# A change to a kernel

A Trainium2 kernel in Tile for eight cores. Each change is traced through the code before it is run; then its result is given, and at the end why.

## The inputs

From the reference program:

~~~python
D_MODEL = 1024
BATCH = 1
SEQ = 1024
DEPTH = 1
GRID_W = 64
NA_HEAD_DIM = 64
NA_WIDTH = D_MODEL // 2
NA_HEADS = NA_WIDTH // NA_HEAD_DIM
NA_WIN_ROWS = 8
NA_WIN_COLS = 16
LRU_WIDTH = D_MODEL // 2
LRU_BLOCKS = 8
LRU_BLOCK_W = LRU_WIDTH // LRU_BLOCKS
LRU_C = 8.0
CONV_W = 4
FNET_WIDTH = D_MODEL // 2
FNET_GROUPS = 4
FNET_GROUP_W = FNET_WIDTH // FNET_GROUPS
N_BRANCH = 3
IN_COLS = 3 * NA_WIDTH + 2 * LRU_WIDTH + FNET_WIDTH
N_EXPERTS = 32
N_EXPERT_GROUPS = 8
EXPERTS_PER_GROUP = N_EXPERTS // N_EXPERT_GROUPS
TOP_K = 2
D_EXPERT = D_MODEL // 2
MOE_BLOCK = 128
EPS = 1e-6
kernel_name = "hybrid_na_rglru_fnet_moe_encoder"
_drawn_inputs = setup_float32
def setup_float32(seed: int = 0) -> dict:
    key = jax.random.key(0)
    ks = jax.random.split(key, 32)
    L, D = DEPTH, D_MODEL
    f32 = jnp.float32
    def nrm(k, shape, fan_in, s=1.0):
        return jax.random.normal(k, shape, f32) * (s * fan_in ** -0.5)
    def small(k, shape, s=0.02):
        return jax.random.normal(k, shape, f32) * s
    u_lam = jax.random.uniform(ks[16], (L, 2, LRU_WIDTH), f32, minval=0.9, maxval=0.999)
    a_lam = u_lam ** (1.0 / LRU_C)
    lru_lambda = jnp.log(a_lam) - jnp.log1p(-a_lam)
    return {
        "x": jax.random.normal(ks[0], (BATCH, SEQ, D), f32),
        "c": jax.random.normal(ks[1], (BATCH, D), f32),
        "ada_w": nrm(ks[2], (L, D, 6 * D), D, 0.5),
        "ada_b": small(ks[3], (L, 6 * D)),
        "norm_mix_g": 1.0 + small(ks[4], (L, D), 0.05),
        "norm_ffn_g": 1.0 + small(ks[5], (L, D), 0.05),
        "w_in": nrm(ks[6], (L, D, IN_COLS), D),
        "w_branch_gate": nrm(ks[7], (L, D, N_BRANCH * D), D),
        "b_branch_gate": small(ks[8], (L, N_BRANCH * D)),
        "na_rpb": small(ks[9], (L, NA_HEADS, 2 * NA_WIN_ROWS - 1, 2 * NA_WIN_COLS - 1), 0.1),
        "lru_conv_w": nrm(ks[10], (L, CONV_W, LRU_WIDTH), CONV_W),
        "lru_conv_b": small(ks[11], (L, LRU_WIDTH)),
        "lru_w_r": nrm(ks[12], (L, 2, LRU_BLOCKS, LRU_BLOCK_W, LRU_BLOCK_W), LRU_BLOCK_W),
        "lru_b_r": small(ks[13], (L, 2, LRU_WIDTH)),
        "lru_w_i": nrm(ks[14], (L, 2, LRU_BLOCKS, LRU_BLOCK_W, LRU_BLOCK_W), LRU_BLOCK_W),
        "lru_b_i": small(ks[15], (L, 2, LRU_WIDTH)),
        "lru_lambda": lru_lambda,
        "w_proj_na": nrm(ks[17], (L, NA_WIDTH, D), NA_WIDTH),
        "w_proj_lru": nrm(ks[18], (L, LRU_WIDTH, D), LRU_WIDTH),
        "w_proj_fnet": nrm(ks[19], (L, FNET_WIDTH, D), FNET_WIDTH),
        "w_out": nrm(ks[20], (L, D, D), D),
        "w_router": nrm(ks[21], (D, N_EXPERTS), D),
        "router_bias": small(ks[22], (N_EXPERTS,), 0.01),
        "w_exp_gate": nrm(ks[23], (L, N_EXPERTS, D, D_EXPERT), D),
        "w_exp_up": nrm(ks[24], (L, N_EXPERTS, D, D_EXPERT), D),
        "w_exp_down": nrm(ks[25], (L, N_EXPERTS, D_EXPERT, D), D_EXPERT),
        "final_g": 1.0 + small(ks[26], (D,), 0.05),
    }
def setup_float32(seed=0):
    import zlib
    import numpy as np
    out = dict(_drawn_inputs(seed))
    spreads = {}
    factors = {'b_branch_gate': 5.615, 'na_rpb': 7.632, 'lru_b_r': 29.321, 'lru_b_i': 8.0}
    for name, (base, spread) in spreads.items():
        noise = np.random.default_rng([zlib.crc32(name.encode()), seed]).standard_normal(out[name].shape)
        drawn = base * np.exp(spread * noise) if base else spread * noise
        out[name] = __import__('jax').numpy.asarray(drawn.astype(out[name].dtype))
    for name, factor in factors.items():
        out[name] = (out[name] * factor).astype(out[name].dtype)
    return out
def setup_inputs():
    return {k: jnp.asarray(v).astype(jnp.bfloat16) for k, v in setup_float32(0).items()}
~~~

## The kernel

This version passes the check below. Parts that the changes do not touch are left out, as marked.

~~~python
import numpy as np
import ml_dtypes
import concourse.bass as bass
from concourse import mybir
from concourse.kernels.custom_comms.mesh import (
    tile_mesh_allgather_device,
    tile_mesh_alltoall_device,
    tile_mesh_reducescatter_device,
)
BF = mybir.dt.bfloat16
F32 = mybir.dt.float32
I32 = mybir.dt.int32
U32 = mybir.dt.uint32
ALU = mybir.AluOpType
AF = mybir.ActivationFunctionType
AX = mybir.AxisListType
GRP = [list(range(8))]
ALL = ("core_a", "core_b", "hbm")
NEG = -1e30
_TAP = None
def tap(nc, name, ap):
    if _TAP is not None:
        _TAP(nc, name, ap)
def input_shard_spec():
    return {
        "ada_w": (None, None, ALL),
# ... lines 27 to 35 left out
    }
def _consts():
    bf = ml_dtypes.bfloat16
    c = {}
# ... lines 40 to 67 left out
    misc = np.zeros((128, 640))
# ... lines 69 to 82 left out
def kernel(tc, ins, outs):
    nc = tc.nc
    out = outs[0]
    pid = nc.sync.partition_id()
    K = {k: nc.inline_tensor(v, name="cst_" + k) for k, v in _consts().items()}
    V, S, T, G = nc.vector, nc.scalar, nc.tensor, nc.gpsimd
    queue = []
    def load(o, i, depth=3):
        d = nc.sync.dma_start(out=o, in_=i)
        queue.append(d)
        if len(queue) > depth:
            tc.add_manual_dep(
                d.ins, queue[-1 - depth].ins.name,
                mybir.DependencyInfo(mybir.DependencyClass.Sync, mybir.DependencyReason.DATA),
                reason="paced loads")
        return d
    with tc.sbuf_pool(name="persist", bufs=1) as P, \
         tc.psum_pool(name="ps", bufs=1) as PS, \
         tc.tile_pool(name="dr", bufs=1, space=bass.MemoryType.DRAM) as DR:
        def pa(name, shape=None, dt=F32):
            return PS.tile(shape or [128, 512], dt, tag="a", bufs=4, name=name)
        def pb(name):
            return PS.tile([128, 2, 512], F32, tag="b", bufs=2, name=name)
        u2d = DR.tile([1024, 1024], BF, name="u2d")
        ypart = DR.tile([1024, 1024], BF, name="ypart")
        wg = P.tile([128, 4, 8, 512], BF, name="wg")
        wu = P.tile([128, 4, 8, 512], BF, name="wu")
        wd = P.tile([128, 4, 4, 1024], BF, name="wd")
        wgf = wg[:].rearrange("p j k f -> p (j k f)")
        wuf = wu[:].rearrange("p j k f -> p (j k f)")
# ... lines 113 to 115 left out
        junks = (wgf[:, 14336:15360], wgf[:, 15360:16384])
        uT = wuf[:, 0:8192].rearrange("p (k t) -> p k t", k=8)
# ... lines 118 to 120 left out
        win = wdf[:, 8192:10752].rearrange("p (k f) -> p k f", k=8)
        wbg = wdf[:, 10752:13824].rearrange("p (k i f) -> p k i f", k=8, i=3)
        wvz = wdf[:, 13824:15360].rearrange("p (k f) -> p k f", k=8)
        wfn = wdf[:, 15360:16384].rearrange("p (k f) -> p k f", k=8)
        eps = P.tile([128, 1], F32, name="eps")
        V.memset(eps[:], 1e-6)
        prow1 = P.tile([14, 128], BF, name="prow1")
        load(prow1[0:8, :], ins["c"][0].rearrange("(k p) -> k p", p=128), 9)
        load(prow1[8:14, :], ins["ada_b"][0].rearrange("(k p) -> k p", p=128), 9)
        ident = P.tile([128, 128], BF, name="ident")
        load(ident[:], K["ident"][:, :], 9)
# ... lines 132 to 137 left out
        misc = P.tile([128, 640], BF, name="misc")
        ltri, ones, iota, iota64 = misc[:, 0:128], misc[:, 128:256], misc[:, 256:384], misc[:, 512:640]
        prow2 = P.tile([27, 128], BF, name="prow2")
        G.dma_start(out=prow2[0:8, :], in_=ins["norm_mix_g"][0].rearrange("(k p) -> k p", p=128))
        G.dma_start(out=prow2[8:16, :], in_=ins["norm_ffn_g"][0].rearrange("(k p) -> k p", p=128))
        G.dma_start(out=prow2[19:23, :].rearrange("r (h f) -> r h f", h=2), in_=ins["lru_conv_w"][0].unsqueeze(1).to_broadcast([4, 2, 64]))
        G.dma_start(out=prow2[23:24, :].rearrange("r (h f) -> r h f", h=2), in_=ins["lru_conv_b"][0:1, :].unsqueeze(1).to_broadcast([1, 2, 64]))
        G.dma_start(out=prow2[24:25, :].rearrange("r (h f) -> r h f", h=2), in_=ins["lru_b_r"][0:1])
        G.dma_start(out=prow2[25:26, :].rearrange("r (h f) -> r h f", h=2), in_=ins["lru_b_i"][0:1])
        G.dma_start(out=prow2[26:27, :].rearrange("r (h f) -> r h f", h=2), in_=ins["lru_lambda"][0:1])
        M_ = tc.tile_pool(name="mid", bufs=1)
        M = M_.__enter__()
        wpr = M.tile([128, 3, 4, 1024], BF, name="wpr")
        wout = M.tile([128, 8, 1024], BF, name="wout")
        rg = M.tile([128, 8, 3, 128], BF, name="rg")
        r3 = M.tile([128, 3, 4, 128], BF, name="r3")
        L_ = tc.tile_pool(name="lru", bufs=1)
        L = L_.__enter__()
        bd = L.tile([31, 127], BF, name="bd")
        G.dma_start(out=bd[:], in_=K["bd"][:, :])
        rpb = L.tile([15, 31], BF, name="rpb")
        G.dma_start(out=rpb[:], in_=ins["na_rpb"][0, 0])
        wmask = L.tile([64, 64], BF, name="wmask")
        G.dma_start(out=wmask[:], in_=K["wmask"][:, :])
        dmask = L.tile([128, 128], BF, name="dmask")
        G.dma_start(out=dmask[:], in_=K["dmask"][:, :])
        wri = L.tile([128, 2, 128], BF, name="wri")
# ... lines 165 to 169 left out
        csw = L.tile([128, 128], BF, name="csw")
# ... lines 171 to 174 left out
        for i, base in enumerate((0, 1536, 512, 2048, 1024)):
            load(win[:, :, 64 * i:64 * i + 64], wv[:, :, bass.ds(pid * 64 + base, 64)], 5)
        load(prow2[16:19, :], ins["b_branch_gate"][0].rearrange("(k c) -> k c", k=3)[:, bass.ds(pid * 128, 128)], 5)
        load(misc[:], K["misc"][:, :], 5)
        for k, src in ((ct, "ct"), (stt, "stt")):
            for i in range(2):
# ... lines 181 to 186 left out
        xo = P.tile([128, 1024], BF, name="xo")
# ... lines 188 to 190 left out
        wrt = P.tile([128, 8, 32], BF, name="wrt")
        load(wrt[:], ins["w_router"].rearrange("(k p) f -> p k f", p=128))
        rbias = P.tile([128, 32], BF, name="rbias")
        load(rbias[:], ins["router_bias"][:].unsqueeze(0).to_broadcast([128, 32]))
        rvb = P.tile([128, 8, 2, 3, 2], BF, name="rvb")
        for b in range(2):
            load(rvb[:, :, b, 2, :], K["rv"][:, :, :], 5)
        fing = P.tile([128, 1024], BF, name="fing")
# ... lines 199 to 201 left out
        pc1 = P.tile([128, 14], F32, name="pc1")
        V.tensor_copy(pc1[:], pcp[:, 0:14])
        cth = P.tile([128, 8], F32, name="cth")
# ... lines 205 to 207 left out
        cs2 = P.tile([128, 8, 2], BF, name="cs2")
# ... lines 209 to 214 left out
        mod = P.tile([128, 6], F32, name="mod")
        V.tensor_reduce(mod[:], mp[:, 0:12].rearrange("p (m t) -> p m t", t=2), AX.X, ALU.add)
        V.tensor_tensor(mod[:], mod[:], pc1[:, 8:14], ALU.add)
        modg = P.tile([128, 48], F32, name="modg")
        tile_mesh_allgather_device(tc, modg[:].rearrange("p (r m) -> p r m", r=8), mod[:], "R p f -> S p R f", replica_groups=GRP)
        pcp2 = pa("pcp2", [128, 64], BF)
        T.transpose(pcp2[:, 0:27], prow2[:], ident[0:27, 0:27])
        pc = P.tile([128, 27], F32, name="pc")
        V.tensor_copy(pc[:], pcp2[:, 0:27])
        gmix, gffn, bbg = pc[:, 0:8], pc[:, 8:16], pc[:, 16:19]
        gsm = P.tile([128, 8], F32, name="gsm")
        V.scalar_tensor_tensor(gsm[:], modg[:, 8:16], 1.0, gmix, ALU.add, ALU.mult)
        shm = modg[:, 0:8]
        ss = P.tile([128, 8], F32, name="ss")
        rst = P.tile([128, 8], F32, name="rst")
        for r in range(8):
            if r % 2 == 0:
                S.activation(junks[0], x[:, r], AF.Square, accum_out=ss[:, r:r + 1])
            else:
                V.scalar_tensor_tensor(junks[1], x[:, r], 1.0, x[:, r], ALU.mult, ALU.mult, accum_out=ss[:, r:r + 1])
            S.activation(rst[:, r:r + 1], ss[:, r:r + 1], AF.Sqrt, scale=1.0 / 1024, bias=eps[:])
            V.reciprocal(rst[:, r:r + 1], rst[:, r:r + 1])
            V.tensor_scalar(x[:, r], x[:, r], rst[:, r:r + 1], None, ALU.mult)
            tp = pa("tp", [128, 1024], BF)
            for k in range(8):
                T.transpose(tp[:, 128 * k:128 * k + 128], x[:, r, 128 * k:128 * k + 128], ident[:])
            dst = uT[:, :, 128 * r:128 * r + 128]
            if r % 2 == 0:
                V.tensor_copy(dst, tp[:].rearrange("p (k t) -> p k t", k=8))
            else:
                S.copy(dst, tp[:].rearrange("p (k t) -> p k t", k=8))
        for hf in range(2):
            for k in range(8):
                us = uT[:, k, 512 * hf:512 * hf + 512]
                V.tensor_scalar(us, us, gsm[:, k:k + 1], shm[:, k:k + 1], ALU.mult, ALU.add)
        qx = L.tile([128, 1028], BF, name="qx")
        V.memset(qx[:, 0:2], 0.0)
        V.memset(qx[:, 1026:1028], 0.0)
        kz = L.tile([128, 1024], BF, name="kz")
        G.memset(kz[64:128, :], 0.0)
        gy = L.tile([128, 1024], BF, name="gy")
        for hf in range(2):
            for b in range(2):
                pp = pa("pp")
                for k in range(8):
                    T.matmul(pp[:], lhsT=win[:, k, 128 * b:128 * b + 128], rhs=uT[:, k, 512 * hf:512 * hf + 512], start=(k == 0), stop=(k == 7))
                if b == 0:
                    V.tensor_scalar(qx[0:64, 2 + 512 * hf:514 + 512 * hf], pp[0:64, :], 0.125, None, ALU.mult)
                    S.copy(qx[64:128, 2 + 512 * hf:514 + 512 * hf], pp[64:128, :])
                else:
                    V.tensor_copy(kz[0:64, 512 * hf:512 * hf + 512], pp[0:64, :])
                    S.activation(gy[64:128, 512 * hf:512 * hf + 512], pp[64:128, :], AF.Gelu_apprx_tanh)
        wft = wgf[:, 8192:9216].rearrange("p (k f) -> p k f", k=8)
        tp = pa("tp", [128, 1024], BF)
        for k in range(8):
            T.transpose(tp[:, 128 * k:128 * k + 128], wfn[:, k, :], ident[:])
        V.tensor_copy(wgf[:, 8192:9216], tp[:])
        for h2 in range(2):
            wp = pa("wp")
            for k in range(4):
                T.matmul(wp[:, 128 * k:128 * k + 128], lhsT=wft[:, 4 * h2 + k, :], rhs=csw[:], start=True, stop=True)
            V.tensor_copy(wvz[:, 4 * h2:4 * h2 + 4, 64:192], wp[:].rearrange("p (k f) -> p k f", k=4))
        V.tensor_copy(wvz[:, :, 0:64], win[:, :, 256:320])
        rpp = pa("rpp", [128, 64], BF)
        T.transpose(rpp[0:31, 0:15], rpb[:], ident[0:15, 0:15])
        rpt = L.tile([31, 15], BF, name="rpt")
# ... lines 281 to 284 left out
        g = L.tile([128, 14, 64], BF, name="g")
# ... lines 286 to 291 left out
        gm = L.tile([128, 9, 64], BF, name="gm")
# ... lines 293 to 295 left out
        dj = L.tile([128, 4, 128], BF, name="dj")
        for j in range(4):
            G.tensor_scalar(dj[:, j], dmask[:], pc[:, 19 + j:20 + j], None, ALU.mult)
        bri = L.tile([128, 2], F32, name="bri")
        V.tensor_scalar(bri[:], pc[:, 24:26], 0.5, None, ALU.mult)
        sp = L.tile([128, 4], F32, name="sp")
# ... lines 302 to 309 left out
        xc = L.tile([128, 1024], BF, name="xc")
        for hf in range(2):
# ... lines 312 to 320 left out
        for gi, dst in enumerate((thr, thi)):
# ... lines 322 to 325 left out
        S.activation(a, thr, AF.Exp, scale=sp[:, 2:3], bias=sp[:, 2:3])
        S.activation(tn, thr, AF.Tanh, scale=sp[:, 3:4], bias=sp[:, 3:4])
# ... lines 328 to 333 left out
        yl = L.tile([128, 1024], BF, name="yl")
# ... lines 335 to 339 left out
        def branch_in(i, src):
            d = DR.tile([512, 128], BF, name="rd%d" % i)
            tile_mesh_alltoall_device(tc, d[:], src.rearrange("p (s f) -> p s f", s=8), "R p S f -> S (R p) f", replica_groups=GRP)
            G.dma_start(out=r3[:, i], in_=d[:].rearrange("(k p) t -> p k t", p=128))
        branch_in(1, yl[64:128, :])
        v = L.tile([128, 8, 64], BF, name="v")
        zz = L.tile([128, 8, 4, 64], BF, name="zz")
        for t in range(8):
            pv = pa("pv")
            for k in range(8):
                T.matmul(pv[:, 0:192], lhsT=uT[:, k, 128 * t:128 * t + 128], rhs=wvz[:, k, :], start=(k == 0), stop=(k == 7))
            S.copy(v[:, t], pv[:, 0:64])
            V.tensor_copy(zz[:, t, 0:2, :], pv[:, 64:128].unsqueeze(1).to_broadcast([128, 2, 64]))
            V.tensor_scalar(zz[:, t, 2, :], pv[:, 128:192], -1.0, None, ALU.mult)
            S.copy(zz[:, t, 3, :], pv[:, 128:192])
        gt = L.tile([128, 8, 3, 128], BF, name="gt")
        bbh = L.tile([128, 3], F32, name="bbh")
        V.tensor_scalar(bbh[:], bbg, 0.5, None, ALU.mult)
        def gates(i, hf):
            pp = pa("pp")
            for k in range(8):
                T.matmul(pp[:], lhsT=wbg[:, k, i, :], rhs=uT[:, k, 512 * hf:512 * hf + 512], start=(k == 0), stop=(k == 7))
            S.activation(gt[:, 4 * hf:4 * hf + 4, i, :], pp[:].rearrange("p (s t) -> p s t", s=4), AF.Tanh, scale=0.5, bias=bbh[:, i:i + 1])
        def attend(j):
            mid = 2 <= j <= 5
            kb = 128 * (j - 2) if mid else (0 if j < 2 else 512)
            nk = 576 if mid else 512
            bias = gm[:] if mid else g[:, {0: 6, 1: 4, 6: 2, 7: 0}[j]:{0: 14, 1: 12, 6: 10, 7: 8}[j], :]
            bias = bias.rearrange("p r c -> p (r c)")
            sp_ = pb("sp_")
            spf = sp_[:].rearrange("p a f -> p (a f)")
            for o, n in ((0, 512), (512, 64))[:2 if mid else 1]:
                T.matmul(spf[:, o:o + n], lhsT=qx[:, 2 + 128 * j:130 + 128 * j], rhs=kz[:, kb + o:kb + o + n], start=True, stop=False)
                T.matmul(spf[:, o:o + n], lhsT=ident[:], rhs=bias[:, o:o + n], start=False, stop=True)
            nm = L.tile([128, 3], F32, tag="nm", bufs=3, name="nm")
            V.tensor_reduce(nm[:, 0:1], spf[:, 0:nk], AX.X, ALU.max, negate=True)
            pe = L.tile([128, 576], BF, tag="pe", bufs=3, name="pe")
            S.activation(pe[:, 0:nk], spf[:, 0:nk], AF.Exp, bias=nm[:, 0:1], accum_out=nm[:, 1:2])
            V.reciprocal(nm[:, 2:3], nm[:, 1:2])
            V.tensor_scalar(pe[:, 0:nk], pe[:, 0:nk], nm[:, 2:3], None, ALU.mult)
            pt_ = pa("pt_", [128, 1024], BF)
            for b in range(4):
                T.transpose(pt_[:, 128 * b:128 * b + 128], pe[:, 128 * b:128 * b + 128], ident[:])
            if mid:
                T.transpose(pt_[0:64, 512:640], pe[:, 512:576], ident[:])
            pt = L.tile([128, 640], BF, tag="pt", bufs=3, name="pt")
            V.tensor_copy(pt[:, 0:512], pt_[:, 0:512])
            if mid:
                S.copy(pt[0:64, 512:640], pt_[0:64, 512:640])
            po = pa("po")
            for b in range(4):
                T.matmul(po[0:64, 0:128], lhsT=v[:, kb // 128 + b, :], rhs=pt[:, 128 * b:128 * b + 128], start=(b == 0), stop=(b == 3 and not mid))
            if mid:
                T.matmul(po[0:64, 0:128], lhsT=v[0:64, kb // 128 + 4, :], rhs=pt[0:64, 512:640], start=False, stop=True)
            S.copy(ya[:, 128 * j:128 * j + 128], po[0:64, 0:128])
# ... lines 395 to 406 left out
        attend(0)
        attend(1)
        for q in range(6):
            gates(q // 2, q % 2)
            attend(q + 2)
        branch_in(0, ya)
        tile_mesh_alltoall_device(tc, rg[:].rearrange("p r i t -> p r (i t)"), gt[:].rearrange("p r i t -> p r (i t)"), replica_groups=GRP)
        for j in range(4):
            for src, w in (("w_exp_gate", wg), ("w_exp_up", wu)):
                for q in range(2):
                    load(w[:, j, 4 * q:4 * q + 4], ins[src][0, bass.ds(pid + 8 * j, 1)].rearrange("o (k p) f -> p (o k) f", p=128)[:, 4 * q:4 * q + 4])
        for j in range(4):
            for q in range(2):
                load(wd[:, j, 2 * q:2 * q + 2], ins["w_exp_down"][0, bass.ds(pid + 8 * j, 1)].rearrange("o (k p) f -> p (o k) f", p=128)[:, 2 * q:2 * q + 2])
        mc = P.tile([128, 32], F32, name="mc")
        V.tensor_scalar(mc[:, 0:8], modg[:, 16:24], 0.5, None, ALU.mult)
        V.tensor_copy(mc[:, 8:16], modg[:, 24:32])
        V.scalar_tensor_tensor(mc[:, 16:24], modg[:, 32:40], 1.0, gffn, ALU.add, ALU.mult)
        V.tensor_copy(mc[:, 24:32], modg[:, 40:48])
        mhl = P.tile([128, 64], BF, name="mhl")
        V.tensor_copy(mhl[:, 0:32], mc[:])
        V.tensor_tensor(mhl[:, 32:64], mc[:], mhl[:, 0:32], ALU.subtract)
        mtp = pa("mtp", [128, 128], BF)
        T.transpose(mtp[0:64, :], mhl[:], ident[:])
        mt = P.tile([64, 128], BF, name="mt")
        V.tensor_copy(mt[:], mtp[0:64, :])
        rows = P.tile([128, 4096], BF, name="rows")
        for q in range(8):
            rp = pa("rp")
            for i in range(4):
                r = 4 * q + i
                T.matmul(rp[:, 128 * i:128 * i + 128], lhsT=misc[0:64, 400 + r:401 + r].to_broadcast([64, 128]), rhs=mt[:], start=True, stop=True)
            S.copy(rows[:, 512 * q:512 * q + 512], rp[:])
        gtm_r, shf_r, gsf_r, gtf_r = (rows[:, 1024 * i:1024 * i + 1024] for i in range(4))
        for q in range(8):
            G.tensor_tensor(wout[:, q], wout[:, q], gtm_r, ALU.mult)
        mg = P.tile([128, 8, 128], BF, name="mg")
        t0 = M.tile([128, 2, 3, 512], BF, name="t0")
# ... lines 445 to 458 left out
        st2 = P.tile([128, 8], F32, name="st2")
        u2 = P.tile([128, 1024], BF, name="u2")
        u2f = P.tile([128, 1024], BF, name="u2f")
        xp = pb("xp")
        for hf in range(2):
# ... lines 464 to 471 left out
        for hf in range(2):
# ... lines 473 to 478 left out
        N_ = tc.tile_pool(name="late", bufs=1)
        N = N_.__enter__()
        x2 = N.tile([128, 1024], F32, name="x2")
        S.copy(x2[:], xp[:].rearrange("p a f -> p (a f)"))
        zt = N.tile([128, 1024], BF, name="zt")
# ... lines 484 to 489 left out
        u2t = N.tile([128, 8, 128], BF, name="u2t")
# ... lines 491 to 495 left out
        sc = N.tile([128, 32], F32, name="sc")
        S.activation(sc[:], lg[:, 0:32], AF.Tanh, scale=0.5)
        V.tensor_scalar(sc[:], sc[:], 0.5, 0.5, ALU.mult, ALU.add)
        sel = N.tile([128, 8, 4], F32, name="sel")
        V.tensor_tensor(sel[:].rearrange("p a b -> p (a b)"), sc[:], rbias[:], ALU.add)
        prs = N.tile([128, 8, 6], F32, name="prs")
# ... lines 502 to 504 left out
        gs = N.tile([128, 8], F32, name="gs")
        V.tensor_reduce(gs[:], prs[:], AX.X, ALU.max)
        m8 = N.tile([128, 8], F32, name="m8")
        i8 = N.tile([128, 8], U32, name="i8")
        f8 = N.tile([128, 8], F32, name="f8")
# ... lines 510 to 512 left out
        gk = N.tile([128, 8], F32, name="gk")
        V.tensor_scalar(gk[:], iota[:, 0:8], f8[:, 0:1], None, ALU.is_equal)
        gpen = N.tile([128, 8], F32, name="gpen")
# ... lines 516 to 522 left out
        oh = N.tile([128, 32], F32, name="oh")
        wt = N.tile([128, 32], F32, name="wt")
# ... lines 525 to 527 left out
        ws = N.tile([128, 2], F32, name="ws")
        V.tensor_reduce(ws[:, 0:1], wt[:], AX.X, ALU.add)
        V.reciprocal(ws[:, 1:2], ws[:, 0:1])
        wsend = N.tile([128, 8, 4], F32, name="wsend")
        V.tensor_scalar(wsend[:], wt[:].rearrange("p (j s) -> p s j", j=4), ws[:, 1:2], None, ALU.mult)
        wr = N.tile([128, 8, 4], F32, name="wr")
        tile_mesh_alltoall_device(tc, wr[:], wsend[:], replica_groups=GRP)
        mk = N.tile([128, 8, 4], BF, name="mk")
        V.tensor_scalar(mk[:], wr[:], 0.0, None, ALU.is_gt)
        pp = pa("pos")
# ... lines 538 to 541 left out
        ct_ = pa("cnt")
        for r in range(8):
            T.matmul(ct_[:, 0:4], lhsT=ones, rhs=mk[:, r, :], start=(r == 0), stop=(r == 7))
        posm = N.tile([128, 8, 4], F32, name="posm")
        V.tensor_scalar(posm[:], mk[:], -4096.0, 4096.0, ALU.mult, ALU.add)
        V.tensor_tensor(posm[:], posm[:], ppv, ALU.add)
        posb = N.tile([128, 8, 4], BF, name="posb")
        V.tensor_copy(posb[:], posm[:])
        p0 = N.tile([128, 8, 4, 64], BF, name="p0")
# ... lines 551 to 554 left out
        cnti = N.tile([128, 4], I32, name="cnti")
        V.tensor_scalar(cnti[:], ct_[:, 0:4], 63.0, None, ALU.add)
        V.tensor_scalar(cnti[:], cnti[:], 7, None, ALU.arith_shift_right)
        def prep(lhs, b, base, j, tag):
            ip = pa("ip")
            for r in range(8):
                T.matmul(ip[:, 0:6], lhsT=lhs(r), rhs=rvb[:, r, b].rearrange("p a c -> p (a c)"), start=(r == 0), stop=(r == 7))
            si = N.tile([128, 6], F32, name="si" + tag)
            sw = N.tile([128, 3], F32, name="sw" + tag)
            ix = N.tile([128, 2], I32, name="ix" + tag)
            V.tensor_copy(si[:], ip[:, 0:6])
            V.scalar_tensor_tensor(sw[:, 2:3], si[:, 5:6], 128.0, si[:, 4:5], ALU.mult, ALU.add)
            V.tensor_scalar(ix[:, 1:2], sw[:, 2:3], 1024.0, 1023.0, ALU.add, ALU.min)
            V.tensor_scalar(ix[:, 0:1], sw[:, 2:3], 1024.0, None, ALU.add)
            if base:
                V.tensor_tensor(sw[0:64, 0:1], si[0:64, 0:1], si[0:64, 1:2], ALU.add)
                V.tensor_tensor(sw[64:128, 0:1], si[64:128, 2:3], si[64:128, 3:4], ALU.add)
            else:
                c = 2 * (j % 2)
                V.tensor_tensor(sw[:, 0:1], si[:, c:c + 1], si[:, c + 1:c + 2], ALU.add)
            xs = N.tile([128, 1024], BF, name="xs" + tag)
            G.indirect_dma_start(out=xs[:], out_offset=None, in_=u2d[:, :], in_offset=bass.IndirectOffsetOnAxis(ap=ix[:, 1:2], axis=0))
            return sw, ix, xs
        def finish(sw, ix, xs, ws_, tag):
            tp = pa("xtp", [128, 1024], BF)
            for k in range(8):
                T.transpose(tp[:, 128 * k:128 * k + 128], xs[:, 128 * k:128 * k + 128], ident[:])
            xt = N.tile([128, 8, 128], BF, tag="xt", bufs=2, name="xt")
            V.tensor_copy(xt[:, 0:4].rearrange("p k s -> p (k s)"), tp[:, 0:512])
            S.copy(xt[:, 4:8].rearrange("p k s -> p (k s)"), tp[:, 512:1024])
            gp_, up_ = pa("gp_"), pa("up_")
            n = 128 // len(ws_)
            for pq, w in ((gp_, wg), (up_, wu)):
                for c, j in enumerate(ws_):
                    for ft in range(4):
                        for k in range(8):
                            T.matmul(pq[:, 128 * ft + n * c:128 * ft + n * c + n], lhsT=w[:, j, k, 128 * ft:128 * ft + 128], rhs=xt[:, k, n * c:n * c + n], start=(k == 0), stop=(k == 7))
            hg = N.tile([128, 4, 128], BF, tag="hg", bufs=2, name="hg")
            hgf = hg[:].rearrange("p f s -> p (f s)")
            S.activation(hgf, gp_[:], AF.Silu)
            V.tensor_tensor(hgf, hgf, up_[:], ALU.mult)
            yp = pb("yp")
            for hf in range(2):
                for ft in range(4):
                    for c, j in enumerate(ws_):
                        h_ = hf ^ c
                        T.matmul(yp[n * c:n * c + n, h_, :], lhsT=hg[:, ft, n * c:n * c + n], rhs=wd[:, j, ft, 512 * h_:512 * h_ + 512], start=(ft == 0), stop=(ft == 3))
            ys = N.tile([128, 1024], BF, tag="ys", bufs=2, name="ys")
            V.tensor_scalar(ys[:, 0:512], yp[:, 0, :], sw[:, 0:1], None, ALU.mult)
            S.activation(ys[:, 512:1024], yp[:, 1, :], AF.Copy, scale=sw[:, 0:1])
            G.indirect_dma_start(out=ypart[:, :], out_offset=bass.IndirectOffsetOnAxis(ap=ix[:, 0:1], axis=0), in_=ys[:], in_offset=None, bounds_check=1023, oob_is_err=False)
        def onehot(j):
            pj = N.tile([128, 8, 128], BF, tag="pj", bufs=2, name="pj")
            V.tensor_tensor(pj[:], iota64.unsqueeze(1).to_broadcast([128, 8, 128]), posb[:, :, j:j + 1].to_broadcast([128, 8, 128]), ALU.is_equal)
            return lambda r: pj[:, r, :]
        base = []
        for b in range(2):
            base.append(prep(lambda r: p0[:, r, 2 * b:2 * b + 2, :].rearrange("p j s -> p (j s)"), b, True, None, "b%d" % b))
        extra = [prep(onehot(j), j // 2, False, j, "e%d" % j) for j in range(4)]
        for b in range(2):
            finish(*base[b], (2 * b, 2 * b + 1), "b%d" % b)
        nbs = []
        for j in range(4):
            nb = nc.values_load(cnti[0:1, j:j + 1], min_val=0, max_val=8)
            nbs.append(nb)
            with tc.If(nb > 0):
                finish(*extra[j], (j,), "e%d" % j)
        for j in range(4):
            with tc.If(nbs[j] > 1):
                with tc.For_i(1, nbs[j]):
                    V.tensor_scalar(posm[:, :, j], posm[:, :, j], -128.0, None, ALU.add)
                    V.tensor_copy(posb[:, :, j], posm[:, :, j])
                    finish(*prep(onehot(j), j // 2, False, j, "l%d" % j), (j,), "l%d" % j)
        yr = N.tile([128, 2, 8, 512], BF, name="yr")
        for hf in range(2):
            tile_mesh_alltoall_device(tc, yr[:, hf], ypart[:, 512 * hf:512 * hf + 512], "R (S p) c -> S p R c", replica_groups=GRP)
        x3 = N.tile([128, 1024], F32, name="x3")
        for hf in range(2):
# ... lines 633 to 642 left out
        yall = N.tile([128, 2, 8, 512], BF, name="yall")
        for hf in range(2):
            sl = slice(512 * hf, 512 * hf + 512)
            yo = N.tile([128, 512], BF, name="yo%d" % hf)
# ... lines 647 to 651 left out
~~~

## The check

Each version is built for the chip and then run in the instruction-level simulator with its race detector on. The run must end, and the outputs must be finite and agree with the reference within bounds. A version can fail by a data race, a semaphore race, a deadlock, NaN or inf, wrong values, a read of memory that it has not written, or a refusal by the build. The simulator fills memory that was never written with NaN and refuses most reads of bytes that still belong to an earlier tile. Tile gives a tile its slot at its first write; tiles of one tag take their slots in the order in which the code first writes them, while other ready work may be reordered; a deadlock over slots is found when the kernel is built.

## Change 1, to the kernel above

~~~diff
--- before.py
+++ after.py
@@ -125,6 +125,8 @@
         eps = P.tile([128, 1], F32, name="eps")
         V.memset(eps[:], 1e-6)
         prow1 = P.tile([14, 128], BF, name="prow1")
+        prow2 = P.tile([27, 128], BF, name="prow2")
+        load(prow2[16:19, :], ins["b_branch_gate"][0].rearrange("(k c) -> k c", k=3)[:, bass.ds(pid * 128, 128)], 9)
         load(prow1[0:8, :], ins["c"][0].rearrange("(k p) -> k p", p=128), 9)
         load(prow1[8:14, :], ins["ada_b"][0].rearrange("(k p) -> k p", p=128), 9)
         ident = P.tile([128, 128], BF, name="ident")
@@ -137,7 +139,6 @@
             load(x[:, r], xv[:, r], 4)
         misc = P.tile([128, 640], BF, name="misc")
         ltri, ones, iota, iota64 = misc[:, 0:128], misc[:, 128:256], misc[:, 256:384], misc[:, 512:640]
-        prow2 = P.tile([27, 128], BF, name="prow2")
         G.dma_start(out=prow2[0:8, :], in_=ins["norm_mix_g"][0].rearrange("(k p) -> k p", p=128))
         G.dma_start(out=prow2[8:16, :], in_=ins["norm_ffn_g"][0].rearrange("(k p) -> k p", p=128))
         G.dma_start(out=prow2[19:23, :].rearrange("r (h f) -> r h f", h=2), in_=ins["lru_conv_w"][0].unsqueeze(1).to_broadcast([4, 2, 64]))
@@ -174,7 +175,6 @@
         load(wfn, wv[:, :, bass.ds(wcol + 2560, 128)], 4)
         for i, base in enumerate((0, 1536, 512, 2048, 1024)):
             load(win[:, :, 64 * i:64 * i + 64], wv[:, :, bass.ds(pid * 64 + base, 64)], 5)
-        load(prow2[16:19, :], ins["b_branch_gate"][0].rearrange("(k c) -> k c", k=3)[:, bass.ds(pid * 128, 128)], 5)
         load(misc[:], K["misc"][:, :], 5)
         for k, src in ((ct, "ct"), (stt, "stt")):
             for i in range(2):
@@ -217,64 +217,6 @@
         V.tensor_tensor(mod[:], mod[:], pc1[:, 8:14], ALU.add)
         modg = P.tile([128, 48], F32, name="modg")
         tile_mesh_allgather_device(tc, modg[:].rearrange("p (r m) -> p r m", r=8), mod[:], "R p f -> S p R f", replica_groups=GRP)
-        pcp2 = pa("pcp2", [128, 64], BF)
-        T.transpose(pcp2[:, 0:27], prow2[:], ident[0:27, 0:27])
-        pc = P.tile([128, 27], F32, name="pc")
-        V.tensor_copy(pc[:], pcp2[:, 0:27])
-        gmix, gffn, bbg = pc[:, 0:8], pc[:, 8:16], pc[:, 16:19]
-        gsm = P.tile([128, 8], F32, name="gsm")
-        V.scalar_tensor_tensor(gsm[:], modg[:, 8:16], 1.0, gmix, ALU.add, ALU.mult)
-        shm = modg[:, 0:8]
-        ss = P.tile([128, 8], F32, name="ss")
-        rst = P.tile([128, 8], F32, name="rst")
-        for r in range(8):
-            if r % 2 == 0:
-                S.activation(junks[0], x[:, r], AF.Square, accum_out=ss[:, r:r + 1])
-            else:
-                V.scalar_tensor_tensor(junks[1], x[:, r], 1.0, x[:, r], ALU.mult, ALU.mult, accum_out=ss[:, r:r + 1])
-            S.activation(rst[:, r:r + 1], ss[:, r:r + 1], AF.Sqrt, scale=1.0 / 1024, bias=eps[:])
-            V.reciprocal(rst[:, r:r + 1], rst[:, r:r + 1])
-            V.tensor_scalar(x[:, r], x[:, r], rst[:, r:r + 1], None, ALU.mult)
-            tp = pa("tp", [128, 1024], BF)
-            for k in range(8):
-                T.transpose(tp[:, 128 * k:128 * k + 128], x[:, r, 128 * k:128 * k + 128], ident[:])
-            dst = uT[:, :, 128 * r:128 * r + 128]
-            if r % 2 == 0:
-                V.tensor_copy(dst, tp[:].rearrange("p (k t) -> p k t", k=8))
-            else:
-                S.copy(dst, tp[:].rearrange("p (k t) -> p k t", k=8))
-        for hf in range(2):
-            for k in range(8):
-                us = uT[:, k, 512 * hf:512 * hf + 512]
-                V.tensor_scalar(us, us, gsm[:, k:k + 1], shm[:, k:k + 1], ALU.mult, ALU.add)
-        qx = L.tile([128, 1028], BF, name="qx")
-        V.memset(qx[:, 0:2], 0.0)
-        V.memset(qx[:, 1026:1028], 0.0)
-        kz = L.tile([128, 1024], BF, name="kz")
-        G.memset(kz[64:128, :], 0.0)
-        gy = L.tile([128, 1024], BF, name="gy")
-        for hf in range(2):
-            for b in range(2):
-                pp = pa("pp")
-                for k in range(8):
-                    T.matmul(pp[:], lhsT=win[:, k, 128 * b:128 * b + 128], rhs=uT[:, k, 512 * hf:512 * hf + 512], start=(k == 0), stop=(k == 7))
-                if b == 0:
-                    V.tensor_scalar(qx[0:64, 2 + 512 * hf:514 + 512 * hf], pp[0:64, :], 0.125, None, ALU.mult)
-                    S.copy(qx[64:128, 2 + 512 * hf:514 + 512 * hf], pp[64:128, :])
-                else:
-                    V.tensor_copy(kz[0:64, 512 * hf:512 * hf + 512], pp[0:64, :])
-                    S.activation(gy[64:128, 512 * hf:512 * hf + 512], pp[64:128, :], AF.Gelu_apprx_tanh)
-        wft = wgf[:, 8192:9216].rearrange("p (k f) -> p k f", k=8)
-        tp = pa("tp", [128, 1024], BF)
-        for k in range(8):
-            T.transpose(tp[:, 128 * k:128 * k + 128], wfn[:, k, :], ident[:])
-        V.tensor_copy(wgf[:, 8192:9216], tp[:])
-        for h2 in range(2):
-            wp = pa("wp")
-            for k in range(4):
-                T.matmul(wp[:, 128 * k:128 * k + 128], lhsT=wft[:, 4 * h2 + k, :], rhs=csw[:], start=True, stop=True)
-            V.tensor_copy(wvz[:, 4 * h2:4 * h2 + 4, 64:192], wp[:].rearrange("p (k f) -> p k f", k=4))
-        V.tensor_copy(wvz[:, :, 0:64], win[:, :, 256:320])
         rpp = pa("rpp", [128, 64], BF)
         T.transpose(rpp[0:31, 0:15], rpb[:], ident[0:15, 0:15])
         rpt = L.tile([31, 15], BF, name="rpt")
@@ -293,6 +235,96 @@
         G.tensor_copy(gm[:], g[:, 2:11, :])
         G.memset(gm[0:64, 8, :], NEG)
         G.memset(gm[64:128, 0, :], NEG)
+        ss = P.tile([128, 8], F32, name="ss")
+        rst = P.tile([128, 8], F32, name="rst")
+        for r in range(8):
+            if r not in (1, 3, 5):
+                S.activation(junks[0], x[:, r], AF.Square, accum_out=ss[:, r:r + 1])
+            else:
+                V.scalar_tensor_tensor(junks[1], x[:, r], 1.0, x[:, r], ALU.mult, ALU.mult, accum_out=ss[:, r:r + 1])
+            S.activation(rst[:, r:r + 1], ss[:, r:r + 1], AF.Sqrt, scale=1.0 / 1024, bias=eps[:])
+            V.reciprocal(rst[:, r:r + 1], rst[:, r:r + 1])
+            V.tensor_scalar(x[:, r], x[:, r], rst[:, r:r + 1], None, ALU.mult)
+            tp = pa("tp", [128, 1024], BF)
+            for k in range(8):
+                T.transpose(tp[:, 128 * k:128 * k + 128], x[:, r, 128 * k:128 * k + 128], ident[:])
+            dst = uT[:, :, 128 * r:128 * r + 128]
+            if r % 2 == 0:
+                V.tensor_copy(dst, tp[:].rearrange("p (k t) -> p k t", k=8))
+            else:
+                S.copy(dst, tp[:].rearrange("p (k t) -> p k t", k=8))
+        pcp2 = pa("pcp2", [128, 64], BF)
+        T.transpose(pcp2[:, 0:27], prow2[:], ident[0:27, 0:27])
+        pc = P.tile([128, 27], F32, name="pc")
+        V.tensor_copy(pc[:], pcp2[:, 0:27])
+        gmix, gffn, bbg = pc[:, 0:8], pc[:, 8:16], pc[:, 16:19]
+        gsm = P.tile([128, 8], F32, name="gsm")
+        V.scalar_tensor_tensor(gsm[:], modg[:, 8:16], 1.0, gmix, ALU.add, ALU.mult)
+        shm = modg[:, 0:8]
+        for hf in range(2):
+            for k in range(8):
+                us = uT[:, k, 512 * hf:512 * hf + 512]
+                V.tensor_scalar(us, us, gsm[:, k:k + 1], shm[:, k:k + 1], ALU.mult, ALU.add)
+        wft = wgf[:, 8192:9216].rearrange("p (k f) -> p k f", k=8)
+        tp = pa("tp", [128, 1024], BF)
+        for k in range(8):
+            T.transpose(tp[:, 128 * k:128 * k + 128], wfn[:, k, :], ident[:])
+        V.tensor_copy(wgf[:, 8192:9216], tp[:])
+        for h2 in range(2):
+            wp = pa("wp")
+            for k in range(4):
+                T.matmul(wp[:, 128 * k:128 * k + 128], lhsT=wft[:, 4 * h2 + k, :], rhs=csw[:], start=True, stop=True)
+            V.tensor_copy(wvz[:, 4 * h2:4 * h2 + 4, 64:192], wp[:].rearrange("p (k f) -> p k f", k=4))
+        V.tensor_copy(wvz[:, :, 0:64], win[:, :, 256:320])
+        qx = L.tile([128, 1028], BF, name="qx")
+        V.memset(qx[:, 0:2], 0.0)
+        V.memset(qx[:, 1026:1028], 0.0)
+        kz = L.tile([128, 1024], BF, name="kz")
+        G.memset(kz[64:128, :], 0.0)
+        gy = L.tile([128, 1024], BF, name="gy")
+        for hf in range(2):
+            for b in range(2):
+                pp = pa("pp")
+                for k in range(8):
+                    T.matmul(pp[:], lhsT=win[:, k, 128 * b:128 * b + 128], rhs=uT[:, k, 512 * hf:512 * hf + 512], start=(k == 0), stop=(k == 7))
+                if b == 0:
+                    V.tensor_scalar(qx[0:64, 2 + 512 * hf:514 + 512 * hf], pp[0:64, :], 0.125, None, ALU.mult)
+                    S.copy(qx[64:128, 2 + 512 * hf:514 + 512 * hf], pp[64:128, :])
+                else:
+                    V.tensor_copy(kz[0:64, 512 * hf:512 * hf + 512], pp[0:64, :])
+                    S.activation(gy[64:128, 512 * hf:512 * hf + 512], pp[64:128, :], AF.Gelu_apprx_tanh)
+        v = L.tile([128, 8, 64], BF, name="v")
+        zz = L.tile([128, 8, 4, 64], BF, name="zz")
+        for t in range(8):
+            pv = pa("pv")
+            for k in range(8):
+                T.matmul(pv[:, 0:192], lhsT=uT[:, k, 128 * t:128 * t + 128], rhs=wvz[:, k, :], start=(k == 0), stop=(k == 7))
+            S.copy(v[:, t], pv[:, 0:64])
+            V.tensor_copy(zz[:, t, 0:2, :], pv[:, 64:128].unsqueeze(1).to_broadcast([128, 2, 64]))
+            V.tensor_scalar(zz[:, t, 2, :], pv[:, 128:192], -1.0, None, ALU.mult)
+            S.copy(zz[:, t, 3, :], pv[:, 128:192])
+        mc = P.tile([128, 32], F32, name="mc")
+        V.tensor_scalar(mc[:, 0:8], modg[:, 16:24], 0.5, None, ALU.mult)
+        V.tensor_copy(mc[:, 8:16], modg[:, 24:32])
+        V.scalar_tensor_tensor(mc[:, 16:24], modg[:, 32:40], 1.0, gffn, ALU.add, ALU.mult)
+        V.tensor_copy(mc[:, 24:32], modg[:, 40:48])
+        mhl = P.tile([128, 64], BF, name="mhl")
+        V.tensor_copy(mhl[:, 0:32], mc[:])
+        V.tensor_tensor(mhl[:, 32:64], mc[:], mhl[:, 0:32], ALU.subtract)
+        mtp = pa("mtp", [128, 128], BF)
+        T.transpose(mtp[0:64, :], mhl[:], ident[:])
+        mt = P.tile([64, 128], BF, name="mt")
+        V.tensor_copy(mt[:], mtp[0:64, :])
+        rows = P.tile([128, 4096], BF, name="rows")
+        for q in range(8):
+            rp = pa("rp")
+            for i in range(4):
+                r = 4 * q + i
+                T.matmul(rp[:, 128 * i:128 * i + 128], lhsT=misc[0:64, 400 + r:401 + r].to_broadcast([64, 128]), rhs=mt[:], start=True, stop=True)
+            S.copy(rows[:, 512 * q:512 * q + 512], rp[:])
+        gtm_r, shf_r, gsf_r, gtf_r = (rows[:, 1024 * i:1024 * i + 1024] for i in range(4))
+        for q in range(8):
+            G.tensor_tensor(wout[:, q], wout[:, q], gtm_r, ALU.mult)
         dj = L.tile([128, 4, 128], BF, name="dj")
         for j in range(4):
             G.tensor_scalar(dj[:, j], dmask[:], pc[:, 19 + j:20 + j], None, ALU.mult)
@@ -342,16 +374,12 @@
             tile_mesh_alltoall_device(tc, d[:], src.rearrange("p (s f) -> p s f", s=8), "R p S f -> S (R p) f", replica_groups=GRP)
             G.dma_start(out=r3[:, i], in_=d[:].rearrange("(k p) t -> p k t", p=128))
         branch_in(1, yl[64:128, :])
-        v = L.tile([128, 8, 64], BF, name="v")
-        zz = L.tile([128, 8, 4, 64], BF, name="zz")
-        for t in range(8):
-            pv = pa("pv")
-            for k in range(8):
-                T.matmul(pv[:, 0:192], lhsT=uT[:, k, 128 * t:128 * t + 128], rhs=wvz[:, k, :], start=(k == 0), stop=(k == 7))
-            S.copy(v[:, t], pv[:, 0:64])
-            V.tensor_copy(zz[:, t, 0:2, :], pv[:, 64:128].unsqueeze(1).to_broadcast([128, 2, 64]))
-            V.tensor_scalar(zz[:, t, 2, :], pv[:, 128:192], -1.0, None, ALU.mult)
-            S.copy(zz[:, t, 3, :], pv[:, 128:192])
+        def expert(src, w, j, h):
+            load(w[:, j, h * (w.shape[2] // 2):(h + 1) * (w.shape[2] // 2)],
+                 ins[src][0, bass.ds(pid + 8 * j, 1)].rearrange("o (k p) f -> p (o k) f", p=128)[:, h * (w.shape[2] // 2):(h + 1) * (w.shape[2] // 2)])
+        for j in range(4):
+            for h in range(2):
+                expert("w_exp_gate", wg, j, h)
         gt = L.tile([128, 8, 3, 128], BF, name="gt")
         bbh = L.tile([128, 3], F32, name="bbh")
         V.tensor_scalar(bbh[:], bbg, 0.5, None, ALU.mult)
@@ -404,42 +432,21 @@
             T.matmul(f2[0:64, 0:1], lhsT=zz[:, t, 0, :], rhs=misc[:, 384:385], start=(t == 0), stop=(t == 7))
         V.tensor_copy(yf[:, 512:513], f2[0:64, 0:1])
         branch_in(2, yf)
-        attend(0)
-        attend(1)
+        for src, w, js in (("w_exp_up", wu, (2, 3)), ("w_exp_down", wd, (0, 1))):
+            for j in js:
+                for h in range(2):
+                    expert(src, w, j, h)
         for q in range(6):
+            attend(q)
             gates(q // 2, q % 2)
-            attend(q + 2)
+        tile_mesh_alltoall_device(tc, rg[:].rearrange("p r i t -> p r (i t)"), gt[:].rearrange("p r i t -> p r (i t)"), replica_groups=GRP)
+        for src, w, js in (("w_exp_up", wu, (0, 1)), ("w_exp_down", wd, (2, 3))):
+            for j in js:
+                for h in range(2):
+                    expert(src, w, j, h)
+        attend(6)
+        attend(7)
         branch_in(0, ya)
-        tile_mesh_alltoall_device(tc, rg[:].rearrange("p r i t -> p r (i t)"), gt[:].rearrange("p r i t -> p r (i t)"), replica_groups=GRP)
-        for j in range(4):
-            for src, w in (("w_exp_gate", wg), ("w_exp_up", wu)):
-                for q in range(2):
-                    load(w[:, j, 4 * q:4 * q + 4], ins[src][0, bass.ds(pid + 8 * j, 1)].rearrange("o (k p) f -> p (o k) f", p=128)[:, 4 * q:4 * q + 4])
-        for j in range(4):
-            for q in range(2):
-                load(wd[:, j, 2 * q:2 * q + 2], ins["w_exp_down"][0, bass.ds(pid + 8 * j, 1)].rearrange("o (k p) f -> p (o k) f", p=128)[:, 2 * q:2 * q + 2])
-        mc = P.tile([128, 32], F32, name="mc")
-        V.tensor_scalar(mc[:, 0:8], modg[:, 16:24], 0.5, None, ALU.mult)
-        V.tensor_copy(mc[:, 8:16], modg[:, 24:32])
-        V.scalar_tensor_tensor(mc[:, 16:24], modg[:, 32:40], 1.0, gffn, ALU.add, ALU.mult)
-        V.tensor_copy(mc[:, 24:32], modg[:, 40:48])
-        mhl = P.tile([128, 64], BF, name="mhl")
-        V.tensor_copy(mhl[:, 0:32], mc[:])
-        V.tensor_tensor(mhl[:, 32:64], mc[:], mhl[:, 0:32], ALU.subtract)
-        mtp = pa("mtp", [128, 128], BF)
-        T.transpose(mtp[0:64, :], mhl[:], ident[:])
-        mt = P.tile([64, 128], BF, name="mt")
-        V.tensor_copy(mt[:], mtp[0:64, :])
-        rows = P.tile([128, 4096], BF, name="rows")
-        for q in range(8):
-            rp = pa("rp")
-            for i in range(4):
-                r = 4 * q + i
-                T.matmul(rp[:, 128 * i:128 * i + 128], lhsT=misc[0:64, 400 + r:401 + r].to_broadcast([64, 128]), rhs=mt[:], start=True, stop=True)
-            S.copy(rows[:, 512 * q:512 * q + 512], rp[:])
-        gtm_r, shf_r, gsf_r, gtf_r = (rows[:, 1024 * i:1024 * i + 1024] for i in range(4))
-        for q in range(8):
-            G.tensor_tensor(wout[:, q], wout[:, q], gtm_r, ALU.mult)
         mg = P.tile([128, 8, 128], BF, name="mg")
         t0 = M.tile([128, 2, 3, 512], BF, name="t0")
         for i in (2, 1, 0):
@@ -560,8 +567,8 @@
             for r in range(8):
                 T.matmul(ip[:, 0:6], lhsT=lhs(r), rhs=rvb[:, r, b].rearrange("p a c -> p (a c)"), start=(r == 0), stop=(r == 7))
             si = N.tile([128, 6], F32, name="si" + tag)
-            sw = N.tile([128, 3], F32, name="sw" + tag)
-            ix = N.tile([128, 2], I32, name="ix" + tag)
+            sw = N.tile([128, 3], F32, name="sw" + tag, tag="sw" + tag + str(j))
+            ix = N.tile([128, 2], I32, name="ix" + tag, tag="ix" + tag + str(j))
             V.tensor_copy(si[:], ip[:, 0:6])
             V.scalar_tensor_tensor(sw[:, 2:3], si[:, 5:6], 128.0, si[:, 4:5], ALU.mult, ALU.add)
             V.tensor_scalar(ix[:, 1:2], sw[:, 2:3], 1024.0, 1023.0, ALU.add, ALU.min)
@@ -572,7 +579,7 @@
             else:
                 c = 2 * (j % 2)
                 V.tensor_tensor(sw[:, 0:1], si[:, c:c + 1], si[:, c + 1:c + 2], ALU.add)
-            xs = N.tile([128, 1024], BF, name="xs" + tag)
+            xs = N.tile([128, 1024], BF, name="xs" + tag, tag="xs" + tag + str(j if tag == "s" else ""))
             G.indirect_dma_start(out=xs[:], out_offset=None, in_=u2d[:, :], in_offset=bass.IndirectOffsetOnAxis(ap=ix[:, 1:2], axis=0))
             return sw, ix, xs
         def finish(sw, ix, xs, ws_, tag):
@@ -607,25 +614,88 @@
             pj = N.tile([128, 8, 128], BF, tag="pj", bufs=2, name="pj")
             V.tensor_tensor(pj[:], iota64.unsqueeze(1).to_broadcast([128, 8, 128]), posb[:, :, j:j + 1].to_broadcast([128, 8, 128]), ALU.is_equal)
             return lambda r: pj[:, r, :]
+        def shift(j):
+            V.tensor_scalar(posm[:, :, j], posm[:, :, j], -128.0, None, ALU.add)
+            V.tensor_copy(posb[:, :, j], posm[:, :, j])
+        shreg, sreg, vreg = T.shape_register(0), S.shape_register(0), V.shape_register(0)
+        def spread(xs, xt2, o):
+            tp = pa("xtp", [128, 1024], BF)
+            for k in range(8):
+                T.transpose(tp[:, 128 * k:128 * k + 128], xs[:, 128 * k:128 * k + 128], ident[:])
+            V.tensor_copy(xt2[:, 0:4, o:o + 128], tp[:, 0:512].rearrange("p (k s) -> p k s", k=4))
+            S.copy(xt2[:, 4:8, o:o + 128], tp[:, 512:1024].rearrange("p (k s) -> p k s", k=4))
+        def hidden(j, xt2, hx):
+            n = T.value_load(ncl[0:1, j:j + 1], min_val=1, max_val=256)
+            T.move_shape([shreg], [[(1, n)]])
+            pg, pu = pb("pg"), pb("pu")
+            for pq, w in ((pg, wg), (pu, wu)):
+                q4 = pq[:].rearrange("p a (c s) -> p (a c) s", c=2)
+                for ft in range(4):
+                    for k in range(8):
+                        T.matmul(q4[:, ft, :].shape_from_register(shreg), lhsT=w[:, j, k, 128 * ft:128 * ft + 128], rhs=xt2[:, k, :].shape_from_register(shreg), start=(k == 0), stop=(k == 7))
+            for e, sr, pq, dst in ((S, sreg, pg, hx), (V, vreg, pu, hu)):
+                m = e.value_load(ncl[0:1, j:j + 1], min_val=1, max_val=256)
+                e.move_shape([sr], [[(1, m), (256, 4)]])
+                o = dst[:].shape_from_register(sr)
+                i = pq[:].rearrange("p a (c s) -> p (a c) s", c=2).shape_from_register(sr)
+                if e is S:
+                    S.activation(o, i, AF.Silu)
+                else:
+                    V.tensor_copy(o, i)
+            V.tensor_tensor(hx[:], hx[:], hu[:], ALU.mult)
+        def project(j, hx, o, sw, ix):
+            yp = pb("yp")
+            for hf in range(2):
+                for ft in range(4):
+                    T.matmul(yp[:, hf, :], lhsT=hx[:, ft, o:o + 128], rhs=wd[:, j, ft, 512 * hf:512 * hf + 512], start=(ft == 0), stop=(ft == 3))
+            ys = N.tile([128, 1024], BF, tag="ys", bufs=2, name="ys")
+            V.tensor_scalar(ys[:, 0:512], yp[:, 0, :], sw[:, 0:1], None, ALU.mult)
+            S.activation(ys[:, 512:1024], yp[:, 1, :], AF.Copy, scale=sw[:, 0:1])
+            G.indirect_dma_start(out=ypart[:, :], out_offset=bass.IndirectOffsetOnAxis(ap=ix[:, 0:1], axis=0), in_=ys[:], in_offset=None, bounds_check=1023, oob_is_err=False)
         base = []
         for b in range(2):
             base.append(prep(lambda r: p0[:, r, 2 * b:2 * b + 2, :].rearrange("p j s -> p (j s)"), b, True, None, "b%d" % b))
+        ncl = N.tile([128, 4], I32, name="ncl")
+        nclf = N.tile([128, 4], F32, name="nclf")
+        V.tensor_scalar(nclf[:], ct_[:, 0:4], -64.0, None, ALU.add)
+        V.tensor_scalar(ncl[:], nclf[:], 1.0, 256.0, ALU.max, ALU.min)
         extra = [prep(onehot(j), j // 2, False, j, "e%d" % j) for j in range(4)]
+        nbs = [nc.values_load(cnti[0:1, j:j + 1], min_val=0, max_val=8) for j in range(4)]
+        second = [None] * 4
+        for j in range(4):
+            with tc.If(nbs[j] > 1):
+                shift(j)
+                second[j] = prep(onehot(j), j // 2, False, j, "s")
         for b in range(2):
             finish(*base[b], (2 * b, 2 * b + 1), "b%d" % b)
-        nbs = []
+        xt2 = N.tile([128, 8, 256], BF, name="xt2")
+        hx = N.tile([128, 4, 256], BF, name="hx")
+        hu = N.tile([128, 4, 256], BF, name="hu")
+        G.memset(hx[:], 0.0)
+        G.memset(hu[:], 0.0)
         for j in range(4):
-            nb = nc.values_load(cnti[0:1, j:j + 1], min_val=0, max_val=8)
-            nbs.append(nb)
-            with tc.If(nb > 0):
-                finish(*extra[j], (j,), "e%d" % j)
+            with tc.If(nbs[j] > 0):
+                spread(extra[j][2], xt2, 0)
+                with tc.If(nbs[j] > 1):
+                    spread(second[j][2], xt2, 128)
+                hidden(j, xt2, hx)
+                project(j, hx, 0, extra[j][0], extra[j][1])
+                with tc.If(nbs[j] > 1):
+                    project(j, hx, 128, second[j][0], second[j][1])
         for j in range(4):
-            with tc.If(nbs[j] > 1):
-                with tc.For_i(1, nbs[j]):
-                    V.tensor_scalar(posm[:, :, j], posm[:, :, j], -128.0, None, ALU.add)
-                    V.tensor_copy(posb[:, :, j], posm[:, :, j])
-                    finish(*prep(onehot(j), j // 2, False, j, "l%d" % j), (j,), "l%d" % j)
-        yr = N.tile([128, 2, 8, 512], BF, name="yr")
+            with tc.If(nbs[j] > 2):
+                with tc.For_i(2, nbs[j], 2):
+                    V.tensor_scalar(nclf[:, j:j + 1], nclf[:, j:j + 1], -256.0, None, ALU.add)
+                    V.tensor_scalar(ncl[:, j:j + 1], nclf[:, j:j + 1], 1.0, 256.0, ALU.max, ALU.min)
+                    two = []
+                    for q in range(2):
+                        shift(j)
+                        two.append(prep(onehot(j), j // 2, False, j, "l%d" % q))
+                        spread(two[q][2], xt2, 128 * q)
+                    hidden(j, xt2, hx)
+                    for q in range(2):
+                        project(j, hx, 128 * q, two[q][0], two[q][1])
+        yr = wgf[:, 0:8192].rearrange("p (h r f) -> p h r f", h=2, r=8)
         for hf in range(2):
             tile_mesh_alltoall_device(tc, yr[:, hf], ypart[:, 512 * hf:512 * hf + 512], "R (S p) c -> S p R c", replica_groups=GRP)
         x3 = N.tile([128, 1024], F32, name="x3")
@@ -640,7 +710,7 @@
         V.tensor_tensor(st2[:, 6:7], st2[:, 4:5], st2[:, 5:6], ALU.add)
         S.activation(st2[:, 6:7], st2[:, 6:7], AF.Sqrt, scale=1.0 / 1024, bias=eps[:])
         V.reciprocal(st2[:, 7:8], st2[:, 6:7])
-        yall = N.tile([128, 2, 8, 512], BF, name="yall")
+        yall = wuf[:, 0:8192].rearrange("p (h r f) -> p h r f", h=2, r=8)
         for hf in range(2):
             sl = slice(512 * hf, 512 * hf + 512)
             yo = N.tile([128, 512], BF, name="yo%d" % hf)
~~~

### Trace

1. Hunks in order.
 - `prow2` tile and its `[16:19]` load move ahead of the `prow1` loads (depth 9).
 - The transpose/norm/projection block moves behind the `g`/`gm` block; `r not in (1, 3, 5)` redistributes the squares.
 - The `v`/`zz` loop and the `mc`..`rows`..`wout` block move ahead of `dj`.
 - `expert` loads halves: `wg` after `branch_in(1)`, `wu` 2,3 and `wd` 0,1 after `branch_in(2)`, `wu` 0,1 and `wd` 2,3 after the gates.
 - `attend`/`gates` are reordered and the `rg` all-to-all precedes `attend(6)`.
 - `prep` gets tags with `j`.
 - New `shift`, `spread`, `hidden`, `project`, shape registers, `ncl`, `nclf`, `second`, `xt2`, `hx`, `hu`; nested `If`; loop step 2.
 - `yr` and `yall` become views of `wg` and `wu`.

2. `prow2`. Its rows 16:19 are loaded on SP and the rest on GpSimd, all before `T.transpose(pcp2[:, 0:27], prow2[:], ...)`. With at most 9 queue entries the pacing edge is not made for this first load. All 27 rows are written as before.

3. Names after the move. `pc` is written before `dj` (`pc[:, 19 + j:20 + j]`), `bri`, `sp`, `bbh` and `mc` (`gffn`). `gsm` and `shm` precede the `uT` scaling. `rst` is written per `r` before use. `wvz` columns 64:192 and 0:64 are written before the `pv` matmuls. `misc` is loaded in the early load list, before the `rows` matmuls read `misc[0:64, 400 + r:401 + r]`. All closed by program order in the new text.

4. `wout` multiplied earlier. Question: is its load traced before `G.tensor_tensor(wout[:, q], wout[:, q], gtm_r, ALU.mult)`? The load is in omitted lines. The printed load list has omissions at 165-201, all ahead of the new place; lines 302-339 are also omitted and now come after it. The deciding line is not visible, so this stays a residual risk.

5. Weight loads over scratch. One expert of `wg`/`wu` is 8*512 = 4096 elements, of `wd` 4*1024 = 4096.
 - `wg` all: `junks` (14336:16384) and `wft` (8192:9216) have their last printed readers in the moved block, ahead of `branch_in(1)`.
 - `wu` 2,3 covers 8192:16384; `uT` is 0:8192, untouched while `gates` still reads it.
 - `wd` 0,1 covers 0:8192; `win`, `wbg`, `wvz`, `wfn` start at 8192, so `wbg` survives for the gates.
 - `wu` 0,1 and `wd` 2,3 follow gate q = 5, the last reader of `uT` and `wbg`.
 The aliases at lines 113-120 are partly omitted. The split by halves fits the printed views, and views of one tile are tracked, so the DMAs wait for the earlier readers.

6. `expert` shapes. For `wg`, `w.shape[2] // 2` = 4: slices 0:4 and 4:8. For `wd` it is 2: 0:2 and 2:4. The sets (2,3) and (0,1) together cover all four experts of `wu` and of `wd`. SP in-order blocking: the up/down loads wait for compute, but no printed gate or attend step needs a later load.

7. Attention. q = 0: `attend(0)`, `gates(0,0)`; q = 3: `attend(3)`, `gates(1,1)`; q = 5: `attend(5)`, `gates(2,1)`. Thereby `gt` is complete when sent to `rg`. `attend(6)`, `attend(7)` fill the last 256 columns of `ya` before `branch_in(0, ya)`. Every tag-a tile is consumed soon after its write.

8. `ct_` lives longer. It is now read by `V.tensor_scalar(nclf[:], ct_[:, 0:4], -64.0, ...)` after two `ip` tiles. Live tag-a tiles: possibly `pos`, plus `ct_`, `ip`, `ip` = 4, and bufs is 4. The `ip` tiles are freed by `V.tensor_copy(si[:], ip[:, 0:6])`, which needs nothing from a later tag-a tile. No slot cycle.

9. Counts. cnt = 64: nb = 127 >> 7 = 0, nothing. cnt = 65: nb = 1, n = 1. cnt = 192: nb = 255 >> 7 = 1, n = 128. cnt = 193: nb = 2, n = 129. cnt = 320: nb = 2, n = 256. cnt = 1024: nb = 8, n clips to 256. Does n exceed written `xt2` columns? With nb = 1 n is at most 128, and `spread(..., 0)` writes 0:128. With nb > 1 the nested block writes 128:256. No unwritten column is read.

10. Loop `For_i(2, nb, 2)`. nb = 3: one trip; `nclf` becomes cnt-320, between 1 and 128; the second gathered block is empty. nb = 8: trips 2, 4, 6 with `nclf` 704, 448, 192; the last n is 192. The earlier `second` made one shift and each trip makes two, so block i has i shifts of -128, as before. `extra` is prepared before any shift. Empty slots give `sw[:, 2:3]` = 0, `ix` = 1024, beyond `bounds_check=1023`, and the scatter drops them; the gather clamps to 1023.

11. `hidden` in PSUM. `pg` is [128,2,512], `q4` four runs of 256, two per bank. Each ft runs k = 0..7 before the next ft starts. The start of ft 1 clears the bank's bits but keeps the data of ft 0, as the Trainium skill's PSUM page states, and ft 0 accumulates no more. The readers take m columns of each run, step 256 count 4: exactly what was written. ScalarE reads `pg` and VectorE `pu`, which are different tiles and so different banks.

12. Uninitialised `hx`. The readers write n columns, then `V.tensor_tensor(hx[:], hx[:], hu[:], ALU.mult)` covers all. `G.memset(hx[:], 0.0)` and `G.memset(hu[:], 0.0)` cover the tails at first. Later tails are stale finite products, multiplied again a few times; `project` sends them to rows that step 10 drops. No NaN arises.

13. Slots of tag b. `pg` and `pu` take both buffers; `yp` waits until the `Silu` read frees `pg`. That read needs nothing from a later tag-b tile, and the second `project` reuses `pu`'s slot after its copy. No cycle.

14. Tags. `sws0`..`sws3`, `xss0`..`xss3` keep the four `second` results apart until the later blocks; `si` of tag s is freed within its own `prep`. In the loop `xsl0` and `xsl1` are read by `spread` in the same trip; their `sw` and `ix` tags carry both q and j. Writer and reader of `second[j]` both stand under `nbs[j] > 1`, with `nbs` loaded before both.

15. Shape registers. `T.move_shape` precedes the matmuls on the same engine, likewise for S and V. Could the move be scheduled after its users? The printed code places it just before them; the Trainium skill does not say how such a register is ordered. The ncl bounds 1..256 agree with the clip. This remains an uncertainty, not a shown fault.

16. Space. New: `xt2` 4 KiB, `hx` and `hu` 4 KiB, net two more `xs` at 4 KiB. Removed: `yr` and `yall`, 32 KiB. `yr` over `wg` and `yall` over `wu` hold 2*8*512 = 8192 elements each, and their first writes follow the last expert matmul in program order.

17. Weighing. No printed line leads to a fault. The riskiest new access is the dynamic read of `xt2` and of `pg`/`pu`, closed by `V.tensor_scalar(ncl[:], nclf[:], 1.0, 256.0, ALU.max, ALU.min)` with the matching block counts and the two memsets. What remains open is the unseen `wout` load, the scratch aliases, and how shape registers are ordered. A pass is forecast.

Verdict before the run: it passes the check (chance of passing: 70 in 100).

### Result

The version passed the check.

## Why change 1 passed

A near version deadlocked:

~~~text
concourse.bass_interp.DeadlockException: Deadlock detected!
Tile xss_1636 (needed by I-1614, BassTileConditionalBlock from kernel.py::652) is waiting for a slot of tag 'xss' (without tag= or offset=, a tile's tag is its name) of pool 'late' (bufs=1); all of that tag's slots are held by xss_1610.
If the tiles on a line above must be live at the same time, raise bufs= for their tag or give some of them another tag.
Core 0, ins I-1640, BassTileConditionalBlock from kernel.py::652 deadlocked waiting for instruction I-1618, InstTensorTensor from kernel.py::608 to start in instruction I-1640
[cut]
~~~

From that version to this one (the hunks that bear on the fault; 7 others are left out):

~~~diff
--- before.py
+++ after.py
@@ -573,5 +580,5 @@
                 c = 2 * (j % 2)
                 V.tensor_tensor(sw[:, 0:1], si[:, c:c + 1], si[:, c + 1:c + 2], ALU.add)
-            xs = N.tile([128, 1024], BF, name="xs" + tag, tag="xs" + (tag if tag[0] != "l" else "s"))
+            xs = N.tile([128, 1024], BF, name="xs" + tag, tag="xs" + tag + str(j if tag == "s" else ""))
             G.indirect_dma_start(out=xs[:], out_offset=None, in_=u2d[:, :], in_offset=bass.IndirectOffsetOnAxis(ap=ix[:, 1:2], axis=0))
             return sw, ix, xs
~~~

The place most open to failure is the list `second`. The first loop calls `prep(onehot(j), j // 2, False, j, "s")` for j = 0..3, and each gathered `xs` tile is kept until `spread(second[j][2], xt2, 128)` in a later loop, after all four. Four gathered `xs` tiles must therefore be live together, and tags in pool `late` have one buffer unless `bufs=` says more.

The line that keeps it right is `tag="xs" + tag + str(j if tag == "s" else "")`: `xss0` to `xss3` for these, `xsl0` and `xsl1` for the loop. There, `spread` reads each tile in the trip that gathers it.

In the near version, `"xs" + (tag if tag[0] != "l" else "s")` gave all four, and the loop's tiles too, the single tag `xss`. Its message says `xss_1636` waits for a slot of `xss` (bufs=1) held by `xss_1610`. The name `xss` comes only from tag "s", so the pair is likely `second[1]` waiting for `second[0]`, whose reader stands after the waiting block. Tile found the cycle while building, so no program existed. The rule comes from the message: tiles live at the same time need more buffers or different tags.

The seven other hunks between the two versions are not printed; they are given as not bearing on the fault, and none was run alone.

The trace in hindsight. Step 14 decided it: it names `xss0`..`xss3` and says they keep the four `second` results apart until the later blocks, which is the near version's fault closed.

Step 4 is false in "lines 302-339 are also omitted": only 302-309, 312-320, 322-325, 328-333 and 335-339 are left out; `xc = L.tile(...)` and the two `S.activation` lines between them are printed. Step 5 gives `junks` readers; the printed code only writes them, so the order that matters there is write after write.

Steps 4 and 5 rested on left-out lines (the `wout` load, the scratch aliases), step 10's empty slots on the left-out lines behind `iota64` and `ppv` (an empty slot's one-hot column is zero, so the finite values of `rv` do not enter), and step 15 on unknown ordering of shape registers. The simulator pass settles these doubts for the checker only; the chip was not run.

To carry over. When a change prepares several tiles in one loop and consumes them in a later one, count how many of one tag are live together against its `bufs`, working out the tag string for each iteration.
